# A change to a kernel

A Trainium2 kernel in Tile for eight cores. Each change is traced through the code before it is run; then its result is given, and at the end why.

## The inputs

From the reference program:

~~~python
D_MODEL = 1024
BATCH = 1
SEQ = 1024
DEPTH = 2
N_CONV_LAYERS = DEPTH // 2
N_ATTN_LAYERS = DEPTH - N_CONV_LAYERS
N_HEADS = 8
HEAD_DIM = D_MODEL // (2 * N_HEADS)
V_HEAD_DIM = 2 * HEAD_DIM
CONV_WIDTH = 31
FFN_CONV_WIDTH = 3
D_FF = ((8 * D_MODEL // 3 + 255) // 256) * 256
N_BUCKETS = 32
MAX_DISTANCE = 128
MAX_EXACT = N_BUCKETS // 2
Q_BLOCK = 128
EPS = 1e-6
kernel_name = "yoco_conformer_diffattn_hybrid"
_drawn_inputs = setup_float32
def setup_float32(seed: int = 0) -> dict:
    key = jax.random.key(0)
    ks = jax.random.split(key, 25)
    f32 = jnp.float32
    def nrm(k, shape, s):
        return jax.random.normal(k, shape, f32) * s
    D, F, H, A, Bn = D_MODEL, D_FF, N_HEADS, N_CONV_LAYERS, N_ATTN_LAYERS
    return {
        "x": nrm(ks[0], (BATCH, SEQ, D), 1.0),
        "c": nrm(ks[1], (BATCH, D), 1.0),
        "mod_w": nrm(ks[2], (DEPTH, D, 6 * D), D ** -0.5),
        "mod_b": nrm(ks[3], (DEPTH, 6 * D), 0.02),
        "norm_g": 1.0 + nrm(ks[4], (DEPTH, 4, D), 0.05),
        "cm_w1": nrm(ks[5], (A, D, 2 * D), D ** -0.5),
        "cm_b1": nrm(ks[6], (A, 2 * D), 0.02),
        "cm_dw": nrm(ks[7], (A, CONV_WIDTH, D), CONV_WIDTH ** -0.5),
        "cm_dwb": nrm(ks[8], (A, D), 0.02),
        "cm_ln_g": 1.0 + nrm(ks[9], (A, D), 0.05),
        "cm_ln_b": nrm(ks[10], (A, D), 0.02),
        "cm_w2": nrm(ks[11], (A, D, D), D ** -0.5),
        "cm_b2": nrm(ks[12], (A, D), 0.02),
        "kv_norm_g": 1.0 + nrm(ks[13], (D,), 0.05),
        "w_k": nrm(ks[14], (D, H * 2 * HEAD_DIM), D ** -0.5),
        "w_v": nrm(ks[15], (D, H * V_HEAD_DIM), D ** -0.5),
        "w_q": nrm(ks[16], (Bn, D, H * 2 * HEAD_DIM), D ** -0.5),
        "lam": nrm(ks[17], (Bn, 4, HEAD_DIM), 0.1),
        "subln_g": 1.0 + nrm(ks[18], (Bn, V_HEAD_DIM), 0.05),
        "w_o": nrm(ks[19], (Bn, H * V_HEAD_DIM, D), (H * V_HEAD_DIM) ** -0.5),
        "rel_bias": nrm(ks[20], (N_BUCKETS, H), 0.5),
        "ffn_w_in": nrm(ks[21], (DEPTH, D, 2 * F), D ** -0.5),
        "ffn_dw": nrm(ks[22], (DEPTH, FFN_CONV_WIDTH, 2 * F), FFN_CONV_WIDTH ** -0.5),
        "ffn_dwb": nrm(ks[23], (DEPTH, 2 * F), 0.02),
        "ffn_w_out": nrm(ks[24], (DEPTH, F, D), F ** -0.5),
    }
def setup_float32(seed=0):
    import zlib
    import numpy as np
    out = dict(_drawn_inputs(seed))
    spreads = {}
    factors = {'cm_b1': 4.677, 'cm_ln_b': 3.483, 'lam': 3.822, 'ffn_dwb': 3.51}
    for name, (base, spread) in spreads.items():
        noise = np.random.default_rng([zlib.crc32(name.encode()), seed]).standard_normal(out[name].shape)
        drawn = base * np.exp(spread * noise) if base else spread * noise
        out[name] = __import__('jax').numpy.asarray(drawn.astype(out[name].dtype))
    for name, factor in factors.items():
        out[name] = (out[name] * factor).astype(out[name].dtype)
    return out
def setup_inputs():
    return {k: jnp.asarray(v).astype(jnp.bfloat16) for k, v in setup_float32(0).items()}
~~~

## The kernel

This version passes the check below. Parts that the changes do not touch are left out, as marked.

~~~python
import math
import numpy as np
import concourse.bass as bass
from concourse import mybir
from concourse.libnrt import PhysicalAddress
from concourse.replica_groups import get_dma_mask_from_physical, logical_to_physical_core_id
BF = mybir.dt.bfloat16
I32 = mybir.dt.int32
F32 = mybir.dt.float32
ACTF = mybir.ActivationFunctionType
ALU = mybir.AluOpType
AX = mybir.AxisListType
D = 1024
S = 1024
KT = 8
P = 128
F = 2816
NJ = 22
EPS = 1e-6
GROUPS = [list(range(8))]
ALL = ("core_a", "core_b", "hbm")
def input_shard_spec():
    return {
        "x": (None, ALL, None),
        "c": (None, ALL),
        "mod_w": (None, ALL, None),
        "cm_dw": (None, None, ALL),
        "cm_dwb": (None, ALL),
        "w_k": (None, ALL),
        "w_v": (None, ALL),
        "w_q": (None, None, ALL),
        "rel_bias": (None, ALL),
    }
def _bucket(n):
    if n < 16:
        return n
    large = 16 + int(
        np.float32(np.log(np.float32(n) / np.float32(16)))
        / np.float32(math.log(128 / 16))
        * np.float32(16)
    )
    return min(large, 31)
def _bias_onehot():
    oh = np.zeros((32, 384), np.float32)
    mask = np.zeros((1, 384), np.float32)
    for m in range(384):
        n = 255 - m
        if n < 0:
            mask[0, m] = -1e30
        else:
            oh[_bucket(n), m] += 1.0
            oh[31, m] -= 1.0
    return oh, mask
def kernel(tc, ins, outs):
# ... lines 55 to 62 left out
    tscr = nc.dram_tensor("bias_scratch", [1, 384], BF)
    lam_init = 0.8 - 0.6 * math.exp(-0.3)
    pid = nc.partition_id()
    V = nc.vector
    A = nc.scalar
    G = nc.gpsimd
    PE = nc.tensor
    def act(out, in_, func, **kw):
        return A.activation(out, in_, func, **kw)
    with tc.sbuf_pool(name="const", bufs=1) as cp, tc.sbuf_pool(name="wts", bufs=1) as wp, tc.sbuf_pool(
        name="work", bufs=1
    ) as sp:
        conv_guard = tc.sbuf_pool(name="convp", bufs=1)
        cvp = conv_guard.__enter__()
        x_rows = sp.tile([P, D], BF, name="x_rows")
        nc.sync.dma_start(out=x_rows[:], in_=ins["x"][0, :, :])
        ident = cp.tile([P, P], BF, name="ident")
        A.dma_start(out=ident[:], in_=ident_d[:, :])
        c_col = cp.tile([P, 1], BF, name="c_col")
        A.dma_start(out=c_col[:], in_=ins["c"][0:1, :].rearrange("o p -> p o"))
        mw_et = wp.tile([P, 2048], BF, name="mw_e", tag="ffnw", bufs=12)
        mw_e = mw_et[:]
        nc.sync.dma_start(out=mw_e, in_=ins["mod_w"][0, :, 0:2048])
        vA = cp.tile([P, P], BF, name="vA")
        vB = cp.tile([P, P], BF, name="vB")
        vM = cp.tile([96, P], BF, name="vM")
        dwx = cp.tile([32, 4, 32], BF, name="dwx")
        V.memset(dwx[:, 0, :], 0.0)
        def rows(ap, n):
            return ap.rearrange("(r p) -> r p", p=P)
        A.dma_start(out=vA[0:64, :], in_=ins["norm_g"][:, :, :].rearrange("l i (k p) -> (l i k) p", p=P))
        A.dma_start(out=vM[:], in_=ins["mod_b"][:, :].rearrange("l (r p) -> (l r) p", p=P))
        dw0 = ins["cm_dw"][0, :, :]
        dwt, dwo = dw0.tensor, dw0.offset
        G.dma_start(out=vA[66:67, :], in_=ins["cm_dwb"][0:1, :])
        for i in range(4):
            n = 8 if i else 7
            o = dwo + (i - 1) * P if i else dwo + 3 * P
            G.dma_start(out=dwx[32 - 4 * n : 32, i, :], in_=bass.AP(dwt, o, [[4 * P, n], [32, 4], [1, 32]]))
        w1x = wp.tile([P, 2, KT, 256], BF, name="w1x", tag="ffnw", bufs=12)
        w1, w1s = w1x[:, 0], w1x[:, 1]
        for h in range(2):
            nc.sync.dma_start(
                out=w1[:, :, h * P : (h + 1) * P],
                in_=ins["cm_w1"][0, :, bass.ds(pid * P + h * D, P)].rearrange("(k p) c -> p k c", p=P),
            )
        nc.sync.dma_start(
            out=vA[64:66, :], in_=ins["cm_b1"][0, :].rearrange("(h c) -> h c", h=2)[:, bass.ds(pid * P, P)]
        )
        ones = cp.tile([P, P], BF, name="ones")
        V.memset(ones[:], 1.0)
        onesf = cp.tile([1, P], F32, name="onesf")
        V.memset(onesf[:], 1.0)
        nhalf = cp.tile([P, 8], F32, name="nhalf")
        V.memset(nhalf[:], -0.5)
        identf = cp.tile([P, P], F32, name="identf")
        V.tensor_copy(identf[:], ident[:])
        def behind(ins, first):
            tc.add_manual_dep(
                ins.ins,
                first.ins.name,
                mybir.DependencyInfo(mybir.DependencyClass.NoSync, mybir.DependencyReason.DATA),
                reason="bank opener",
            )
        def behind_(ins, first):
            behind(ins, first)
            return ins
        scr = cp.tile([8, 8], BF, name="gate_scr")
        def gate(src):
            gate.n += 1
            return nc.sync.dma_start(out=scr[gate.n : gate.n + 1, 0:2], in_=src)
        gate.n = -1
        def load(g, out, in_):
            d = nc.sync.dma_start(out=out, in_=in_)
            behind(d, g)
            return d
        win = [[None] * 11, [None] * 11]
        wout = [[None] * 6, [None] * 6]
        def ffn_load(gate, l, lo, hi, part=(0, 1)):
            last = gate
            for c in range(lo, hi):
                if c < 11:
                    t = win[l][c]
                    if t is None:
                        t = wp.tile([P, KT, 512], BF, name=f"win{l}_{c}", tag="ffnw", bufs=12)
# ... lines 148 to 154 left out
                else:
                    c -= 11
                    n = 4 if c < 5 else 2
                    t = wp.tile([P, 4, D], BF, name=f"wout{l}_{c}", tag="ffnw", bufs=12)
# ... lines 159 to 167 left out
        def bcast_collective(out, inp, pat, kind):
            with tc.collective(replica_groups=GROUPS, shared_outs=[out], sems=1) as cc:
                (recv,) = cc.sems
                inc = cc.remote_dma_broadcast_einops(out, inp, remote_sem=recv, **{kind: pat})
                cc.wait_inc(recv, inc, acquire=[out])
        grep = cp.tile([P, D], F32, name="grep")
        def gather(parts):
            with tc.collective(replica_groups=GROUPS, shared_outs=[p[0] for p in parts], sems=len(parts)) as cc:
                incs = [
                    cc.remote_dma_broadcast_einops(o, i, remote_sem=r, **{(k or ["repeat"])[0]: pat})
                    for (o, i, pat, *k), r in zip(parts, cc.sems)
                ]
                for p, n, r in zip(parts, incs, cc.sems):
                    cc.wait_inc(r, n, acquire=[p[0]])
        def rstd_col(ss, n, name):
            w = ss.shape[1]
            r = sp.tile([P, w], F32, name=f"r_{name}", tag="rc", bufs=4)
            V.tensor_scalar(r[:], ss, 1.0 / n, EPS, ALU.mult, ALU.add)
            return powhalf(r, w, name)
        def powhalf(r, w, name):
            y = sp.tile([P, w], F32, name=f"y_{name}", tag="ryc", bufs=4)
            powhalf.last = G.tensor_tensor(y[:], r[:, 0:w], nhalf[:, 0:w], ALU.pow)
            return y
        def spread(dst, col):
            return PE.matmul(dst, col.broadcast_to([P, P]), identf[:], start=True, stop=True)
        def gain_spread(dst, Gc, h, first):
            if Gc.name not in gain_spread.done:
                hl_ = cp.tile([P, 2, 8], BF, name=f"hl_{Gc.name}")
# ... lines 196 to 199 left out
            for j in range(4):
                for i in range(2):
                    m = PE.matmul(
                        dst[:, j * P : (j + 1) * P],
                        hl_[:, i, h * 4 + j : h * 4 + j + 1].broadcast_to([P, P]),
                        ident[:],
                        start=(i == 0),
                        stop=(i == 1),
# ... lines 208 to 212 left out
        def bc(ap2, n):
            return ap2.unsqueeze(1).broadcast_to([P, n, P])
        uT = cvp.tile([P, 31 + S], BF, name="uT")
        V.memset(uT[:, 0:31], 0.0)
        x4 = cvp.tile([P, 4, 1052], BF, name="x4")
        t4 = cvp.tile([P, 32, 32], BF, name="t4")
        with tc.psum_pool(name="psA", bufs=1, reuse_waits="tile") as pp:
            ssq = sp.tile([P, 1], F32, name="ssq")
            junk = sp.tile([P, D], BF, name="junk", tag="big", bufs=2)
            V.scalar_tensor_tensor(junk[:], x_rows[:], 1.0, x_rows[:], ALU.mult, ALU.mult, accum_out=ssq[:])
            xms0 = sp.tile([P, 2], F32, name="xms0")
            V.tensor_scalar(xms0[:, 0:1], ssq[:], 1.0 / D, EPS, ALU.mult, ALU.add)
            rs0 = powhalf(xms0, 1, "x0")
            behind(G.tensor_scalar(xms0[:, 1:2], xms0[:, 0:1], -1.0, EPS, ALU.mult, ALU.add), powhalf.last)
            xn = sp.tile([P, D], BF, name="xn_rows", tag="big", bufs=2)
            xnT = sp.tile([P, KT, P], BF, name="xnT0", tag="xnT", bufs=2)
            for h in range(2):
                V.tensor_scalar(xn[:, h * 512 : (h + 1) * 512], x_rows[:, h * 512 : (h + 1) * 512], rs0[:, 0:1], None, ALU.mult)
                pt = pp.tile([P, 4, P], F32, name="pt", tag="a", bufs=4)
                for j in range(4):
                    lastp = PE.matmul(pt[:, j, :], xn[:, (h * 4 + j) * P : (h * 4 + j + 1) * P], ident[:], start=True, stop=True)
                lastc = V.tensor_copy(xnT[:, h * 4 : h * 4 + 2, :], pt[:, 0:2, :])
                act(xnT[:, h * 4 + 2 : h * 4 + 4, :], pt[:, 2:4, :], ACTF.Copy)
            cact = cp.tile([P, 1], BF, name="cact")
            act(cact[:], c_col[:], ACTF.Silu)
            pm = pp.tile([P, 512], F32, name="pm_e", tag="b", bufs=2)
            for t in range(16):
                PE.matmul(pm[:, t : t + 1], mw_e[:, t * P : (t + 1) * P], cact[:], start=True, stop=True)
            mpe = cp.tile([P, 16], F32, name="mpe")
            V.tensor_copy(mpe[:], pm[:, 0:16])
            mge = cp.tile([P, 8, 16], F32, name="mge")
            xg = [sp.tile([P, 8, 2, P], BF, name=f"xg0_{h}", tag=f"xg{h}", bufs=1) for h in range(4)]
            gather(
                [(mge[:], mpe[:], "R p f -> S p R f")]
                + [(xg[h][:], xnT[:, 2 * h : 2 * h + 2, :], "R p k f -> S p R k f") for h in range(4)]
            )
            pv = pp.tile([P, 512], F32, name="pv", tag="b", bufs=2)
            behind(PE.matmul(pv[:, 0:67], vA[0:67, :], ident[0:67, 0:67], start=True, stop=True), lastp)
            PE.matmul(pv[:, 67:163], vM[:], ident[0:96, 0:96], start=True, stop=True)
            pvl = PE.matmul(pv[:, 163:195], dwx[:].rearrange("r i c -> r (i c)"), ident[0:32, 0:32], start=True, stop=True)
            cA = cp.tile([P, 195], F32, name="cA")
            act(cA[:], pv[:, 0:195], ACTF.Copy)
            ng = lambda l, i: cA[:, (l * 4 + i) * 8 : (l * 4 + i) * 8 + 8]
            dwbc = cA[:, 66:67]
            mb = cA[:, 67:163]
            dcl = cA[:, 163:195]
            M = cp.tile([P, 96], F32, name="M")
            V.tensor_reduce(M[:, 0:16], mge[:].rearrange("p r t -> p t r"), AX.X, ALU.add)
            V.tensor_tensor(M[:, 0:16], M[:, 0:16], mb[:, 0:16], ALU.add)
            mv = lambda l, s: M[:, l * 48 + s * 8 : l * 48 + s * 8 + 8]
            Am0 = cp.tile([P, 8], F32, name="Am0")
            V.scalar_tensor_tensor(Am0[:], mv(0, 1), 1.0, ng(0, 0), ALU.add, ALU.mult)
            shb0 = cp.tile([P, 8], BF, name="shb0")
            V.tensor_copy(shb0[:], mv(0, 0))
            for k in range(KT):
                if k % 2 == 0:
                    w1l = V.tensor_scalar(w1s[:, k, :], w1[:, k, :], Am0[:, k : k + 1], None, ALU.mult)
                else:
                    act(w1s[:, k, :], w1[:, k, :], ACTF.Copy, scale=Am0[:, k : k + 1])
            msk = cp.tile([P, 32], F32, name="msk")
            V.tensor_reduce(msk[:], ident[:].rearrange("p (i m) -> p m i", i=4), AX.X, ALU.add)
            tt4 = V.tensor_tensor(
                t4[:],
                msk[:].unsqueeze(1).broadcast_to([P, 32, 32]),
                dcl.unsqueeze(2).broadcast_to([P, 32, 32]),
                ALU.mult,
            )
            behind(tt4, w1l)
            wm = pp.tile([P, 512], F32, name="warm0", tag="a", bufs=4)
            for _ in range(16):
                behind(PE.matmul(wm[:, 0:P], ident[:], ones[:], start=True, stop=True), pvl)
            pu = {}
            for h in range(4):
                for s in range(2):
                    for m in (1, 0):
                        if h == 0:
                            pu[s, m] = pp.tile([P, 512], F32, name=f"pu{s}{m}", tag="a", bufs=4)
# ... lines 290 to 298 left out
                if h == 0:
                    pb = pp.tile([P, 512], F32, name="pb", tag="b", bufs=2)
                    for hh in range(2):
                        for k in range(KT):
                            m = PE.matmul(
                                pb[:, hh : hh + 1], w1[:, k, hh * P : (hh + 1) * P], shb0[:, k : k + 1], start=(k == 0), stop=(k == 7)
                            )
                            behind(m, pul)
                    bab = cp.tile([P, 2], F32, name="bab")
                    V.tensor_tensor(bab[:], pb[:, 0:2], cA[:, 64:66], ALU.add)
            g1 = gate(xg[0][0:1, 0, 0, 0:2])
            lnb_rows = [("cm_ln_g", 0), ("cm_ln_b", 8)]
            mwr = wp.tile([P, 4096], BF, name="mwr", tag="ffnw", bufs=12)
            for h in range(2):
                load(g1, mwr[:, h * 2048 : (h + 1) * 2048], ins["mod_w"][0, :, 2048 + h * 2048 : 4096 + h * 2048])
            w2 = wp.tile([P, KT, D], BF, name="w2", tag="wo")
            def w2_load(k):
                return load(g1, w2[:, k : k + 2, :], ins["cm_w2"][0, k * P : (k + 2) * P, :].rearrange("(k p) c -> p k c", p=P))
            w2_load(0)
            w2_load(2)
            gp = G.tensor_copy(cp.tile([1, 2], BF, name="gp")[:], xg[0][0:1, 0, 0, 0:2])
            def side_load(out, in_):
                behind(G.dma_start(out, in_), gp)
# ... lines 322 to 325 left out
            anti = cp.tile([P, P], BF, name="anti")
            side_load(anti[:], anti_d[:, :])
            oh = cp.tile([32, 384], BF, name="oh")
            side_load(oh[:], oh_d[:, :])
            mrow = cp.tile([1, 384], F32, name="mrow")
            side_load(mrow[:], mask_d[:, :])
            lamr = cp.tile([1, 256], BF, name="lamr")
            side_load(lamr[:], ins["lam"][0:1, :, :].rearrange("o a b -> o (a b)"))
            b2row = cp.tile([1, D], BF, name="b2row")
            side_load(b2row[:], ins["cm_b2"][0:1, :])
            w2_load(4)
            vF = cp.tile([88, 4, P], BF, name="vF")
# ... lines 338 to 340 left out
            relc = cp.tile([32, 1], BF, name="relc")
            load(g1, relc[:], ins["rel_bias"][:, :])
            ffn_load(gl, 0, 0, 1)
            cu = cvp.tile([P, S], BF, name="cu")
            for s in range(2):
                th = cvp.tile([P, 512], BF, name="th", tag="th", bufs=2)
                act(th[:], pu[s, 1][:], ACTF.Sigmoid, bias=bab[:, 1:2])
                m = V.scalar_tensor_tensor(uT[:, 31 + s * 512 : 31 + (s + 1) * 512], pu[s, 0][:], bab[:, 0:1], th[:], ALU.add, ALU.mult)
                if s:
                    behind(m, dvl)
                dvl = m
                lo, hi = (0, 540) if s == 0 else (540, 1052)
                for g in range(4):
                    for i in range(4):
# ... lines 355 to 357 left out
                        if e in (3, 7, 11, 15):
                            act(dst, src, ACTF.Copy)
                        elif e in (1, 6, 9):
                            G.tensor_copy(dst, src)
# ... lines 362 to 366 left out
            pm2 = pp.tile([P, 512], F32, name="pm_r", tag="b", bufs=2)
            for t in range(32):
                pml = PE.matmul(pm2[:, t : t + 1], mwr[:, t * P : (t + 1) * P], cact[:], start=True, stop=True)
            wm = pp.tile([P, 512], F32, name="warmc", tag="a", bufs=4)
            for _ in range(14):
                behind(PE.matmul(wm[:, 0:P], ident[:], ones[:], start=True, stop=True), pml)
            mpr = cp.tile([P, 32], F32, name="mpr")
            behind(V.tensor_copy(mpr[:], pm2[:, 0:32]), dvl)
            mgr = cp.tile([P, 8, 32], F32, name="mgr")
            for s in range(2):
                pcs = pp.tile([P, 512], F32, name=f"pc{s}", tag="b", bufs=2)
                for q in range(8):
                    for g in range(4):
# ... lines 380 to 386 left out
                        )
                cul = act(cu[:, s * 512 : (s + 1) * 512], pcs[:], ACTF.Identity, bias=dwbc)
            cg = sp.tile([P, KT, P], BF, name="cg", tag="xg0", bufs=1)
            gather(
# ... lines 391 to 395 left out
            pf = pp.tile([P, 512], F32, name="pf", tag="b", bufs=2)
            for i in range(4):
                PE.matmul(pf[:, i * 88 : (i + 1) * 88], vF[:, i, :], ident[0:88, 0:88], start=True, stop=True)
            PE.matmul(pf[:, 352:377], vB[0:25, :], ident[0:25, 0:25], start=True, stop=True)
            cF = cp.tile([P, 377], F32, name="cF")
            V.tensor_copy(cF[:], pf[:, 0:377])
            pbias = pp.tile([1, 384], F32, name="pbias", tag="b", bufs=2)
            PE.matmul(pbias[:], relc[:], oh[:], start=True, stop=True)
            trow = cp.tile([1, 384], BF, name="trow")
            V.tensor_tensor(trow[:], pbias[:], mrow[:], ALU.add)
            brev = cp.tile([P, 256], BF, name="brev")
            lp = cp.tile([1, 2, 64], F32, name="lp")
            lv = lamr[:].rearrange("o (a b c) -> o a b c", a=2, b=2)
            behind(V.tensor_tensor(lp[:], lv[:, :, 0, :], lv[:, :, 1, :], ALU.mult), dvl)
            ls = cp.tile([1, 2], F32, name="ls")
            V.tensor_reduce(ls[:], lp[:], AX.X, ALU.add)
            Gm, Af, Gf = {}, {}, {}
            def gains(l, lo, src, first):
                w = src.shape[2]
                T = V.tensor_tensor
                behind(V.tensor_reduce(M[:, lo : lo + w], src.rearrange("p r t -> p t r"), AX.X, ALU.add), first)
                T(M[:, lo : lo + w], M[:, lo : lo + w], mb[:, lo : lo + w], ALU.add)
                for dst, s, i in ((Gm, 2, 1), (Gf, 5, 3)):
                    dst[l] = cp.tile([P, 8], F32, name=f"G{s}_{l}")
                    T(dst[l][:], mv(l, s), ng(l, i), ALU.mult)
                Af[l] = cp.tile([P, 8], F32, name=f"Af_{l}")
                if l:
                    V.scalar_tensor_tensor(Af[l][:], mv(l, 4), 1.0, ng(l, 2), ALU.add, ALU.mult)
            lng, lnb, kvg, subg = (cF[:, 352:360], cF[:, 360:368], cF[:, 368:376], cF[:, 376:377])
            sqc = sp.tile([P, KT, P], BF, name="sqc", tag="big", bufs=2)
# ... lines 426 to 429 left out
            pst = pp.tile([P, 2], F32, name="pst", tag="b", bufs=2)
            wm = pp.tile([P, 512], F32, name="warm1", tag="a", bufs=4)
            def busy(n, m):
                for _ in range(n):
                    m = behind_(PE.matmul(wm[:, 0:P], ident[:], ones[:], start=True, stop=True), m)
                return m
            for i, t in enumerate((cg, sqc)):
# ... lines 437 to 439 left out
            mo = cvp.tile([P, 2], F32, name="mo")
            V.tensor_scalar(mo[:, 0:1], pst[:, 0:1], 1.0 / D, None, ALU.mult)
            V.tensor_scalar(mo[:, 1:2], pst[:, 1:2], 1.0 / D, EPS, ALU.mult, ALU.add)
            var = cvp.tile([P, 1], F32, name="var")
            V.scalar_tensor_tensor(var[:], mo[:, 0:1], mo[:, 0:1], mo[:, 1:2], ALU.mult, ALU.subtract)
            V.tensor_scalar(var[:], var[:], -1.0, EPS, ALU.mult, ALU.max)
            lrs = powhalf(var, 1, "ln")
            ln_pow = powhalf.last
            mu = pp.tile([P, P], F32, name="mu", tag="c", bufs=2)[:]
            musp = spread(mu, mo[:, 0:1])
            musp = busy(11, musp)
            lrb = pp.tile([P, P], F32, name="lrb", tag="c", bufs=2)[:]
            lnsp = spread(lrb, lrs[:])
            lnsp = busy(4, lnsp)
            ctr = sp.tile([P, KT, P], F32, name="ctr", tag="f32t", bufs=1)
            ctn = cvp.tile([P, KT, P], F32, name="ctn")
            act_u = sp.tile([P, KT, P], BF, name="act_u", tag="xg1", bufs=1)
# ... lines 457 to 459 left out
            for h in range(2):
                ks = slice(h * 4, h * 4 + 4)
                for k in range(h * 4, h * 4 + 4):
                    lctn = V.scalar_tensor_tensor(ctn[:, k, :], ctr[:, k, :], lng[:, k : k + 1], lrb, ALU.mult, ALU.mult)
                    lsil = act(act_u[:, k, :], ctn[:, k, :], ACTF.Silu, bias=lnb[:, k : k + 1])
            gains(0, 16, mgr[:], lctn)
            behind(V.scalar_tensor_tensor(Af[0][:], mv(0, 4), 1.0, ng(0, 2), ALU.add, ALU.mult), lctn)
        conv_guard.__exit__(None, None, None)
        hg = [cp.tile([P, 9, 16], BF, name=f"hg{l}") for l in range(2)]
        for l in range(2):
            V.memset(hg[l][:, 0, :], 0.0)
        CH = ((0, 512), (512, 768), (768, 1024))
        def rowproj(pp, src, wt, nk, x, bias_row=None, outer=0, rms_only=False, mid=None):
            y = [pp.tile([P, 512], F32, name=f"yr{c}", tag="gv", bufs=4) for c in range(3)]
            yg = sp.tile([P, D], F32, name="yg", tag="f32t", bufs=1)
            jk = [sp.tile([P, D], BF, name=f"jk{i}", tag="big", bufs=2) for i in range(2)]
            st = sp.tile([P, 3, 3], F32, name="st", tag="rst", bufs=2)
            tot = sp.tile([P, 3], F32, name="tot", tag="rtot", bufs=2)
            def mm(k, c):
                lo, hi = CH[c]
                return PE.matmul(y[c][:, 0 : hi - lo], src(k), wt(k, lo, hi), start=(k == 0 and bias_row is None), stop=(k == nk - 1))
            if bias_row is not None:
                for c, (lo, hi) in enumerate(CH):
                    PE.matmul(y[c][:, 0 : hi - lo], ones[0:1, :], bias_row[:, lo:hi], start=True, stop=False)
            for k in range(outer):
                for c in range(3):
# ... lines 486 to 489 left out
            def on_a(m):
                nonlocal la
                if la is not None:
                    behind(m, la)
                la = m
            def sg(c):
                lo, hi = CH[c]
                on_a(act(jk[0][:, lo:hi], yg[:, lo:hi], ACTF.Square, scale=D**-0.5, accum_out=st[:, c, 1:2]))
            def early_sum():
                G.tensor_scalar(tot[:, 0:1], st[:, 0, 0:1], st[:, 1, 0:1], EPS, ALU.add, ALU.add)
            ym = {}
            def step(kind, c):
# ... lines 502 to 504 left out
                if kind == "s":
                    on_a(act(jk[0][:, lo:hi], yc, ACTF.Square, scale=D**-0.5, accum_out=st[:, c, 0:1]))
                    return
                if kind == "y":
                    m = ym[c] = V.tensor_tensor(yg[:, lo:hi], yc, grep[:, lo:hi], ALU.mult)
                else:
                    m = V.scalar_tensor_tensor(
                        jk[1][:, lo:hi], yg[:, lo:hi], 2.0 / D, x[:, lo:hi], ALU.mult, ALU.mult, accum_out=st[:, c, 2:3]
                    )
                if lv is not None:
# ... lines 515 to 530 left out
        def proj():
            pass
        def warm(pp, n, first, shape=[P, P], tag="gv", on=None):
            w = pp.tile(shape, F32, name="warm", tag=tag, bufs=4)
            if on is not None:
                m = PE.matmul(w[:, 0:16], ident[:], on, start=True, stop=True)
                behind(m, first)
                first = m
            for _ in range(n):
                m = PE.matmul(w[:, 0:P], ident[:], ones[:], start=True, stop=True)
                behind(m, first)
            return m
        def gain_rows(pp, Gc, first, tag="st"):
            out = []
            for h in range(2):
                pg = pp.tile([P, 512], F32, name="pg", tag=tag, bufs=4)
                m = gain_spread(pg, Gc, h, first)
                out.append(pg)
            return out, m
        def stats(pr, xms, name):
            yg, st, tot, _, la, lv, _ = pr
            r = sp.tile([P, 1], F32, name=f"r_{name}", tag="rc", bufs=4)
# ... lines 553 to 556 left out
            tp = sp.tile([P, 1], F32, name=f"tp_{name}", tag="cf", bufs=2)
            behind(G.tensor_tensor(tot[:, 1:3], st[:, 0, 1:3], st[:, 1, 1:3], ALU.add), powhalf.last)
            G.tensor_scalar(tp[:], tot[:, 1:2], rs[:], tot[:, 2:3], ALU.mult, ALU.add)
            def new_rms(lv):
                v = sp.tile([P, 1], F32, name=f"v_{name}", tag="vv1", bufs=2)
                behind(V.scalar_tensor_tensor(v[:], st[:, 2, 1:2], rs[:, 0:1], st[:, 2, 2:3], ALU.mult, ALU.add), lv)
                V.tensor_scalar(v[:], v[:], tp[:, 0:1], rs[:, 0:1], ALU.add, ALU.mult)
                lv = V.tensor_scalar(v[:], v[:], xms[:, 1:2], xms[:, 0:1], ALU.max, ALU.add)
                return powhalf(v, 1, f"{name}2"), lv
            return rs, new_rms, lv
        def residual(pp, pr, x, xms, name, filler):
# ... lines 568 to 570 left out
            xn = sp.tile([P, D], F32, name=f"x_{name}", tag="xr", bufs=2)
            xb = sp.tile([P, D], BF, name=f"xb_{name}", tag="big", bufs=2)
            pt = []
            for h in range(2):
# ... lines 575 to 578 left out
                if h == 0:
                    r2, lv = new_rms(lv)
            behind(act(xb[:, 0:384], xn[:, 0:384], ACTF.Copy, scale=r2[:, 0:1]), la)
            for lo, hi in ((384, 512), (512, 1024)):
                m = V.tensor_scalar(xb[:, lo:hi], xn[:, lo:hi], r2[:, 0:1], None, ALU.mult)
                behind(m, lv)
                lv = m
            for h in range(2):
                p = pp.tile([P, 4, P], F32, name="ptx", tag="st", bufs=4)
# ... lines 588 to 592 left out
        def mean_sq(x, name, first):
            jk = sp.tile([P, D], BF, name="jk2", tag="big", bufs=2)
            xm = sp.tile([P, 2], F32, name=f"xm_{name}", tag="xms", bufs=2)
            mean_sq.act = behind_(act(jk[:], x[:], ACTF.Square, accum_out=xm[:, 0:1]), first)
            G.tensor_scalar(xm[:, 0:1], xm[:, 0:1], 1.0 / D, EPS, ALU.mult, ALU.add)
            G.tensor_scalar(xm[:, 1:2], xm[:, 0:1], -1.0, EPS, ALU.mult, ALU.add)
            return xm
        def ffn(pp, l, pr, x, xms, parts):
            with tc.sbuf_pool(name=f"ffnp{l}", bufs=1, reuse_waits="tile") as fp:
                return ffn_body(pp, fp, l, pr, x, xms, parts)
        def ffn_body(pp, fp, l, pr, x, xms, parts):
            sh = mv(l, 3)
            ht = fp.tile([P, KT, 130], BF, name=f"ht{l}", tag="ht", bufs=1)
            hx = fp.tile([P, KT, 2], F32, name=f"hx{l}", tag="hx", bufs=1)
            hl = fp.tile([P, KT, 2], BF, name=f"hl{l}", tag="hl", bufs=1)
            pgs = []
            def filler(first):
                g, m = gain_rows(pp, Gf[l], warm(pp, 4, first))
                pgs.extend(g)
                return warm(pp, 12, m)
            x, pt, lv, lt = residual(pp, pr, x, xms, f"h{l}", filler)
            def sv(m):
                nonlocal lv
                behind(m, lv)
                lv = m
                return m
# ... lines 619 to 640 left out
            u2 = fp.tile([P, NJ, P], BF, name=f"u2_{l}", tag="u2", bufs=1)
# ... lines 642 to 644 left out
            def gated(j, first):
                sg = fp.tile([P, P], F32, name="sg", tag="sg", bufs=3)
                m = act(sg[:], gated.tt[:, 0, :], ACTF.Silu)
                behind(m, first)
                G.tensor_tensor(u2[:, j, :], sg[:], gated.tt[:, 1, :], ALU.mult)
                return m
            for j in range(NJ):
                c, o = j // 2, (j % 2) * P
                pu = pp.tile([P, 2, 130], F32, name="pgv", tag="gv", bufs=4)
# ... lines 654 to 667 left out
                tt = fp.tile([P, 2, P], F32, name="tt", tag="tt", bufs=3)
# ... lines 669 to 688 left out
            mw1 = [wp.tile([P, 4096 - 2048 * i], BF, name=f"mw1_{i}", tag="ffnw", bufs=12) for i in range(2)]
# ... lines 690 to 693 left out
            mp1 = cp.tile([P, 48], F32, name="mp1")
            le = cp.tile([1, 2], F32, name="le")
            def hook(first):
                pm1 = pp.tile([P, 512], F32, name="pm_1", tag="st", bufs=4)
                first = warm(pp, 8, first)
                for t in range(48):
                    m = PE.matmul(pm1[:, t : t + 1], mw1[t // 32][:, (t % 32) * P : (t % 32 + 1) * P], cact[:], start=True, stop=True)
                    behind(m, first)
                c = act(mp1[:], pm1[:, 0:48], ACTF.Copy)
                e = act(le[:], ls[:], ACTF.Exp)
                behind(e, y[4])
                behind(c, e)
                return warm(pp, 6, m)
            xb = sp.tile([P, KT, P], BF, name="xb_a", tag="xnT", bufs=2)
# ... lines 708 to 719 left out
        def final(pp, fp, pr, x):
            yg = pr[0]
            rs, _, lv = stats(pr, None, "fin")
            PC = ((0, 256), (256, 512), (512, 768), (768, 1024))
            xo = [fp.tile([P, hi - lo], BF, name=f"xo{lo}") for lo, hi in PC]
            fin = [sp.tile([P, 8, 256], BF, name=f"fin{h}", tag=f"xg{h}", bufs=1) for h in range(4)]
# ... lines 726 to 754 left out
        with tc.psum_pool(name="psB", bufs=1, reuse_waits="tile") as pp:
            def first_gain(first):
                for h, pg in enumerate(gain_rows(pp, Gm[0], first)[0]):
                    behind(act(grep[:, h * 512 : h * 512 + 512], pg[:], ACTF.Copy), lsil)
# ... lines 759 to 762 left out
            mg1 = cp.tile([P, 8, 48], F32, name="mg1")
            xg = [sp.tile([P, 8, 2, P], BF, name=f"xg1_{h}", tag=f"xg{h}", bufs=1) for h in range(4)]
# ... lines 765 to 768 left out
        wq = wp.tile([P, KT, P], BF, name="wq")
        wk = wp.tile([P, KT, P], BF, name="wk")
        wv = wp.tile([P, KT, P], BF, name="wv")
# ... lines 772 to 777 left out
        wo = wp.tile([P, KT, D], BF, name="wo", tag="wo")
# ... lines 779 to 781 left out
        oT = ap_.tile([P, S], BF, name="oT")
        so = cp.tile([P, 1], F32, name="so")
        dsil = cp.tile([P, 1], F32, name="dsil")
        epsc = cp.tile([P, 1], F32, name="epsc")
        V.memset(epsc[:], EPS)
        oq = ap_.tile([P, 8, P], BF, name="oq")
        oss = ap_.tile([P, 8], F32, name="oss")
        with tc.psum_pool(name="psC", bufs=1, reuse_waits="tile") as pp:
            lastof = {}
            def seq(e, m):
                if e in lastof:
                    behind(m, lastof[e])
                lastof[e] = m
                return m
            nlam = cp.tile([1, 1], F32, name="nlam")
            wqs = wp.tile([P, KT, P], BF, name="wqs")
            behind(V.tensor_tensor(nlam[:], le[:, 1:2], le[:, 0:1], ALU.subtract), xbl)
            def fold(t, d, col, va=None, aa=None):
                for k in range(KT):
                    if k % 2:
                        fold.a = act(d[:, k, :], t[:, k, :], ACTF.Copy, scale=col[:, k : k + 1])
                        behind(fold.a, aa or proj.last_act)
                    else:
                        m = V.tensor_scalar(d[:, k, :], t[:, k, :], col[:, k : k + 1], None, ALU.mult)
                        behind(m, va or xbl)
                return m
            gains(1, 48, mg1[:], fold(wk, wk, kvg))
            Am1 = cp.tile([P, 8], F32, name="Am1")
            V.scalar_tensor_tensor(Am1[:], mv(1, 1), 1.0, ng(1, 0), ALU.add, ALU.mult)
            V.tensor_scalar(Am1[:], Am1[:], 0.125, None, ALU.mult)
            shb1 = cp.tile([P, 8], BF, name="shb1")
# ... lines 813 to 819 left out
            bq = cp.tile([P, 1], F32, name="bq")
            nlamc = cp.tile([P, 1], F32, name="nlamc")
            kT = ap_.tile([P, S], BF, name="kT")
            qT = ap_.tile([P, S], BF, name="qT")
            vv = ap_.tile([P, KT, P], BF, name="vv")
            pkq, pv_, op_ = {}, {}, {}
            def qk(h, i, wt):
                if h == 0:
                    pkq[i] = pp.tile([P, S], F32, name=f"pkq{i}", tag="s", bufs=3)
                for s in range(2):
                    for k in range(h * 2, h * 2 + 2):
                        seq("pe", PE.matmul(
                            pkq[i][:, s * 512 : (s + 1) * 512], wt[:, k, :], xg[h][:, s * 4 : s * 4 + 4, k % 2, :], start=(k == 0), stop=(k == 7)
                        ))
            def vproj(h, ss=(0, 1)):
                for s in ss:
                    if h == 0:
                        pv_[s] = pp.tile([P, 4, P], F32, name="pvv", tag="pa", bufs=2)
# ... lines 838 to 851 left out
            pbl = pp.tile([P, S], F32, name="pbl", tag="s", bufs=3)
# ... lines 853 to 857 left out
            nid = cp.tile([P, P], F32, name="nid")
# ... lines 859 to 871 left out
            ORDER = (7, 1, 5, 3, 6, 4, 2, 0)
# ... lines 873 to 875 left out
            def score(qb, c):
                n = (qb + 1) * P
                b = st.setdefault(qb, Q())
                if c == 0:
                    b.s, b.mx, b.p = [], [], []
                    b.l = ap_.tile([P, 2], F32, name="l", tag="l", bufs=4)
                s_ = pp.tile([P, S], F32, name=f"s{c}", tag="s", bufs=3)
# ... lines 883 to 899 left out
            def rowmax(qb, c):
                b, n = st[qb], (qb + 1) * P
                mx = ap_.tile([P, 1], F32, name="mx", tag="mx", bufs=4)
                seq("v", V.tensor_reduce(mx[:], b.s[c][:, 0:n], AX.X, ALU.max, negate=True))
                b.mx.append(mx)
            def expo(qb, c):
                b, n = st[qb], (qb + 1) * P
                pr = ap_.tile([P, S], BF, name=f"pr{c}", tag="pr", bufs=5)
                seq("a", act(pr[:, 0:n], b.s[c][:, 0:n], ACTF.Exp, bias=b.mx[c][:], accum_out=b.l[:, c : c + 1]))
                b.p.append(pr)
            def diag(qb):
                b = st[qb]
                b.dg = ap_.tile([P, 2, P], BF, name="dg", tag="dg", bufs=2)
                rl = ap_.tile([P, 2], F32, name="rl", tag="rl", bufs=4)
                seq("v", V.reciprocal(rl[:], b.l[:]))
                e, eng = ("v", V) if qb in ORDER[5:] else ("g", G)
                seq(e, eng.tensor_scalar(b.dg[:, 1, :], nid[:], rl[:, 1:2], None, ALU.mult))
                seq("v", V.tensor_scalar(b.dg[:, 0, :], ident[:], rl[:, 0:1], None, ALU.mult))
            def mix(qb, spare=None):
                b = st[qb]
                b.aT = ap_.tile([P, KT, P], BF, name="aT", tag="aT", bufs=2)
                b.pa = []
                for g in range(0, qb + 1, 4):
                    m = min(4, qb + 1 - g)
                    pa = pp.tile([P, 4, P], F32, name="pa", tag="pa", bufs=2) if spare is None else spare
# ... lines 925 to 930 left out
            def evac(qb, part):
                b = st[qb]
                for g, m, pa in b.pa:
                    if part == "a" and g == 0:
                        seq("a", act(b.aT[:, g : g + m, :], pa[:, 0:m, :], ACTF.Copy))
                    if part == "v" and g or part == "v0":
                        seq("v", V.tensor_copy(b.aT[:, g : g + m, :], pa[:, 0:m, :]))
            def copy_out(qb):
                seq("v", V.tensor_copy(oq[:, ORDER.index(qb), :], st[qb].po[:, 0:P]))
            def value(qb, out=True):
                b = st[qb]
                b.po = pp.tile([P, 512], F32, name="po", tag="pa", bufs=2)
                for kb in range(qb + 1):
                    seq("pe", PE.matmul(b.po[:, 0:P], b.aT[:, kb, :], vv[:, kb, :], start=(kb == 0), stop=(kb == qb)))
                if out:
                    copy_out(qb)
            def sumsq(qb):
                i = ORDER.index(qb)
                jk = ap_.tile([P, P], BF, name="jk", tag="jk", bufs=1)
                seq("a", act(jk[:], oq[:, i, :] if i < 6 else st[qb].po[:, 0:P], ACTF.Square, accum_out=oss[:, i : i + 1]))
            orow = {}
            def head_rms(lo, hi):
                r = sp.tile([P, hi - lo], F32, name=f"r_o{lo}", tag="rc", bufs=4)
                seq("v", V.tensor_scalar(r[:], oss[:, lo:hi], 1.0 / P, EPS, ALU.mult, ALU.add))
                orow[lo] = powhalf(r, hi - lo, f"o{lo}")
            ods = {}
            def head_scale(lo, hi):
                m = hi - lo
                od = ap_.tile([P, m, P], BF, name="od", tag="od" if m > 2 else "dg", bufs=1 if m > 2 else 2)
                for i in range(lo, hi):
                    seq("v", V.tensor_scalar(od[:, i - lo, :], ident[:], orow[lo][:, i - lo : i - lo + 1], None, ALU.mult))
                ods[lo] = od
            def head_out(lo, hi):
                od = ods[lo]
                if lo == 4:
                    head_out.t = pp.tile([P, 8, P], F32, name="pot", tag="s", bufs=3)
                pot = spare[:, 4:8, :] if lo != 4 else head_out.t
                par = ORDER[lo] % 2
                v = oT[:].rearrange("p (a b f) -> p a b f", b=2, f=P)[:, :, par, :]
                for i in range(lo, hi):
                    seq("pe", PE.matmul(pot[:, ORDER[i] // 2, :], oq[:, i, :], od[:, i - lo, :], start=True, stop=True))
                a = sorted(ORDER[i] // 2 for i in range(lo, hi))
                sl = slice(a[0], a[-1] + 1)
                return seq("a", act(v[:, sl, :], pot[:, sl, :], ACTF.Copy, scale=so[:, 0:1]))
# ... lines 975 to 1028 left out
            spare = pp.tile([P, 8, P], F32, name="spare", tag="s", bufs=3)
# ... lines 1030 to 1047 left out
            pg = pp.tile([P, S], F32, name="pg", tag="s", bufs=3)
            def busy(n):
                for _ in range(n):
                    seq("pe", PE.matmul(pg[:, 512:S], ident[:], kT[:, 0:512], start=True, stop=True))
            def next_gain(h):
                seq("pe", gain_spread(pg[:, h * 512 : h * 512 + 512], Gm[1], h, lastof["pe"]))
            def take_gain(h):
                seq("a", act(grep[:, h * 512 : h * 512 + 512], pg[:, h * 512 : h * 512 + 512], ACTF.Copy))
# ... lines 1056 to 1070 left out
        og = sp.tile([P, KT, P], BF, name="og", tag="xg0", bufs=1)
# ... lines 1072 to 1079 left out
~~~

## The check

Each version is built for the chip and then run in the instruction-level simulator with its race detector on. The run must end, and the outputs must be finite and agree with the reference within bounds. A version can fail by a data race, a semaphore race, a deadlock, NaN or inf, wrong values, a read of memory that it has not written, or a refusal by the build. The simulator fills memory that was never written with NaN and refuses most reads of bytes that still belong to an earlier tile. Tile gives a tile its slot at its first write; tiles of one tag take their slots in the order in which the code first writes them, while other ready work may be reordered; a deadlock over slots is found when the kernel is built.

## Change 1, to the kernel above

~~~diff
--- before.py
+++ after.py
@@ -115,6 +115,8 @@
         V.memset(onesf[:], 1.0)
         nhalf = cp.tile([P, 8], F32, name="nhalf")
         V.memset(nhalf[:], -0.5)
+        dtab = cp.tile([P, 1], F32, name="dtab")
+        act(dtab[:], nhalf[:, 0:1], ACTF.Silu)
         identf = cp.tile([P, P], F32, name="identf")
         V.tensor_copy(identf[:], ident[:])
         def behind(ins, first):
@@ -217,13 +219,30 @@
         x4 = cvp.tile([P, 4, 1052], BF, name="x4")
         t4 = cvp.tile([P, 32, 32], BF, name="t4")
         with tc.psum_pool(name="psA", bufs=1, reuse_waits="tile") as pp:
-            ssq = sp.tile([P, 1], F32, name="ssq")
+            ssq = sp.tile([P, 2], F32, name="ssq")
             junk = sp.tile([P, D], BF, name="junk", tag="big", bufs=2)
-            V.scalar_tensor_tensor(junk[:], x_rows[:], 1.0, x_rows[:], ALU.mult, ALU.mult, accum_out=ssq[:])
+            act(junk[:, 512:D], x_rows[:, 512:D], ACTF.Square, scale=D**-0.5, accum_out=ssq[:, 1:2])
+            V.scalar_tensor_tensor(
+                junk[:, 0:512], x_rows[:, 0:512], 1.0 / D, x_rows[:, 0:512], ALU.mult, ALU.mult, accum_out=ssq[:, 0:1]
+            )
             xms0 = sp.tile([P, 2], F32, name="xms0")
-            V.tensor_scalar(xms0[:, 0:1], ssq[:], 1.0 / D, EPS, ALU.mult, ALU.add)
+            V.tensor_scalar(xms0[:, 0:1], ssq[:, 0:1], ssq[:, 1:2], EPS, ALU.add, ALU.add)
             rs0 = powhalf(xms0, 1, "x0")
             behind(G.tensor_scalar(xms0[:, 1:2], xms0[:, 0:1], -1.0, EPS, ALU.mult, ALU.add), powhalf.last)
+            cact = cp.tile([P, 1], BF, name="cact")
+            act(cact[:], c_col[:], ACTF.Silu)
+            pm = pp.tile([P, 512], F32, name="pm_e", tag="b", bufs=2)
+            for t in range(16):
+                PE.matmul(pm[:, t : t + 1], mw_e[:, t * P : (t + 1) * P], cact[:], start=True, stop=True)
+            mpe = cp.tile([P, 16], F32, name="mpe")
+            V.tensor_copy(mpe[:], pm[:, 0:16])
+            pva = pp.tile([P, 512], F32, name="pva", tag="b", bufs=2)
+            PE.matmul(pva[:, 0:64], vA[0:64, :], ident[0:64, 0:64], start=True, stop=True)
+            pvm = PE.matmul(pva[:, 64:160], vM[:], ident[0:96, 0:96], start=True, stop=True)
+            cA = cp.tile([P, 160], F32, name="cA")
+            act(cA[:], pva[:, 0:160], ACTF.Copy)
+            ng = lambda l, i: cA[:, (l * 4 + i) * 8 : (l * 4 + i) * 8 + 8]
+            mb = cA[:, 64:160]
             xn = sp.tile([P, D], BF, name="xn_rows", tag="big", bufs=2)
             xnT = sp.tile([P, KT, P], BF, name="xnT0", tag="xnT", bufs=2)
             for h in range(2):
@@ -233,29 +252,19 @@
                     lastp = PE.matmul(pt[:, j, :], xn[:, (h * 4 + j) * P : (h * 4 + j + 1) * P], ident[:], start=True, stop=True)
                 lastc = V.tensor_copy(xnT[:, h * 4 : h * 4 + 2, :], pt[:, 0:2, :])
                 act(xnT[:, h * 4 + 2 : h * 4 + 4, :], pt[:, 2:4, :], ACTF.Copy)
-            cact = cp.tile([P, 1], BF, name="cact")
-            act(cact[:], c_col[:], ACTF.Silu)
-            pm = pp.tile([P, 512], F32, name="pm_e", tag="b", bufs=2)
-            for t in range(16):
-                PE.matmul(pm[:, t : t + 1], mw_e[:, t * P : (t + 1) * P], cact[:], start=True, stop=True)
-            mpe = cp.tile([P, 16], F32, name="mpe")
-            V.tensor_copy(mpe[:], pm[:, 0:16])
             mge = cp.tile([P, 8, 16], F32, name="mge")
             xg = [sp.tile([P, 8, 2, P], BF, name=f"xg0_{h}", tag=f"xg{h}", bufs=1) for h in range(4)]
             gather(
                 [(mge[:], mpe[:], "R p f -> S p R f")]
                 + [(xg[h][:], xnT[:, 2 * h : 2 * h + 2, :], "R p k f -> S p R k f") for h in range(4)]
             )
-            pv = pp.tile([P, 512], F32, name="pv", tag="b", bufs=2)
-            behind(PE.matmul(pv[:, 0:67], vA[0:67, :], ident[0:67, 0:67], start=True, stop=True), lastp)
-            PE.matmul(pv[:, 67:163], vM[:], ident[0:96, 0:96], start=True, stop=True)
-            pvl = PE.matmul(pv[:, 163:195], dwx[:].rearrange("r i c -> r (i c)"), ident[0:32, 0:32], start=True, stop=True)
-            cA = cp.tile([P, 195], F32, name="cA")
-            act(cA[:], pv[:, 0:195], ACTF.Copy)
-            ng = lambda l, i: cA[:, (l * 4 + i) * 8 : (l * 4 + i) * 8 + 8]
-            dwbc = cA[:, 66:67]
-            mb = cA[:, 67:163]
-            dcl = cA[:, 163:195]
+            pv = pp.tile([P, P], F32, name="pv", tag="c", bufs=2)
+            behind(PE.matmul(pv[:, 0:3], vA[64:67, :], ident[64:67, 64:67], start=True, stop=True), lastp)
+            pvl = PE.matmul(pv[:, 3:35], dwx[:].rearrange("r i c -> r (i c)"), ident[0:32, 0:32], start=True, stop=True)
+            cB = cp.tile([P, 35], F32, name="cB")
+            act(cB[:], pv[:, 0:35], ACTF.Copy)
+            dwbc = cB[:, 2:3]
+            dcl = cB[:, 3:35]
             M = cp.tile([P, 96], F32, name="M")
             V.tensor_reduce(M[:, 0:16], mge[:].rearrange("p r t -> p t r"), AX.X, ALU.add)
             V.tensor_tensor(M[:, 0:16], M[:, 0:16], mb[:, 0:16], ALU.add)
@@ -305,7 +314,7 @@
                             )
                             behind(m, pul)
                     bab = cp.tile([P, 2], F32, name="bab")
-                    V.tensor_tensor(bab[:], pb[:, 0:2], cA[:, 64:66], ALU.add)
+                    V.tensor_tensor(bab[:], pb[:, 0:2], cB[:, 0:2], ALU.add)
             g1 = gate(xg[0][0:1, 0, 0, 0:2])
             lnb_rows = [("cm_ln_g", 0), ("cm_ln_b", 8)]
             mwr = wp.tile([P, 4096], BF, name="mwr", tag="ffnw", bufs=12)
~~~

### Trace

1. The diff, hunk by hunk.
 - Constants: new tile `dtab` [128,1] F32, written by a ScalarE Silu of `nhalf[:, 0:1]`.
 - Row statistics: `ssq` widens to [128,2]. ScalarE squares columns 512:1024 into column 1, VectorE takes 0:512 into column 0, and `xms0` adds the two columns.
 - `cact`, `pm_e` (tag "b") and `mpe` move ahead of the row transposes.
 - New `pva` (tag "b") receives `vA[0:64]` in columns 0:64 and `vM` in 64:160. `cA` shrinks to 160 columns, and `ng` and `mb` follow.
 - `pv` becomes [128,128] on tag "c". Columns 0:3 come from `vA[64:67]`, 3:35 from `dwx`; `cB` [128,35] holds the copy, and `dwbc` and `dcl` are cut from it.
 - `bab` adds `cB[:, 0:2]` in place of `cA[:, 64:66]`.

2. `act(dtab[:], nhalf[:, 0:1], ACTF.Silu)`. Who writes `nhalf` first? `V.memset(nhalf[:], -0.5)` stands two lines above on VectorE, and Tile generates the cross-engine wait from that access. Silu(-0.5) is finite. No printed line reads `dtab`, so nothing downstream can change.

3. Is the mean square still right? ScalarE computes Square(x · D**-0.5) = (x/32)² = x²/1024 and accumulates 512 elements into `ssq[:, 1:2]`. VectorE computes (x · 1/1024) · x over the other 512 into `ssq[:, 0:1]`. Then `V.tensor_scalar(xms0[:, 0:1], ssq[:, 0:1], ssq[:, 1:2], EPS, ALU.add, ALU.add)` yields sum/D + EPS, the same quantity as before. A [P,1] operand as the first scalar with an immediate second is legal; both are F32. `junk` is written in disjoint halves, 0:512 and 512:1024, and both `ssq` columns are written before the add, with tracked dependencies. Values hold.

4. Tag "big", bufs=2: the first writes are still `junk`, then `xn_rows`, then later tiles. No tile was added, so slot rotation is unchanged.

5. Moved `cact`: it reads `c_col`, filled by an ACT-queue DMA near the top. `pm_e` trip t=0 reads `mw_e[:, 0:128]` into column 0, t=7 reads 896:1024 into column 7, t=15 reads 1920:2048 into column 15; 16 columns, all copied into `mpe`. `mw_e` was loaded before. The gather still comes after `mpe` and `xnT`. Could PE be stuck? It waits only for input DMAs and `cact`; nothing there depends on the later transposes.

6. PSUM space. Tags "a" 4 + "b" 2 + "c" 2 = 8 banks of 2 KiB, exactly the 8 available, and "c" already existed for `mu` and `lrb`. Tag "b" order: `pm_e` slot 0, `pva` slot 1, `pb` slot 0 after the `mpe` copy, `pm_r` slot 1 after the `cA` copy. Tag "c" order: `pv`, `mu`, `lrb`; `lrb` takes the slot of `pv`, whose last printed reader is the `cB` copy, long before. No cycle of slot waits appears.

7. Index remap. `pva` 0:64 = 64 `norm_g` rows; `ng(1,3)` = 56:64 is inside. `mb = cA[:, 64:160]` is 96 columns, matching `vM` [96,128]. `pv` 0:3 holds rows 64, 65 (`cm_b1`) and 66 (`cm_dwb`): `cB[:, 0:2]` is the bias pair, `cB[:, 2:3]` is `dwbc`, `cB[:, 3:35]` is 32 columns of `dwx`. Before, these were 64:66, 66:67 and 163:195. All agree. Left-out lines that might read `cA` past 160 cannot be judged here.

8. Readiness of `vA[64:67]`: row 66 from `G.dma_start(out=vA[66:67, :], ...)`, rows 64:66 from the sync DMA. Both precede the matmul in the code, so the read is covered. `ident[64:67, 64:67]` is the 3×3 identity block starting on the same partition 64; a start of 64 is one of the permitted row positions (0/32/64/96). The product is [128,3], the transposed rows. The operand is legal.

9. `pva`: are its two matmuls in conflict? `vA[0:64]` occupies array rows from 0 to 63, `vM` rows 0 to 95. Both include row group 0, so they do not sit on disjoint row tiles. The old `pv` group (67, 96 and 32 rows, all starting at 0) had the same property. This closes for `pva`.

10. `pv`: the same question.
 `PE.matmul(pv[:, 0:3], vA[64:67, :], ident[64:67, 64:67], ...)` contracts 3 rows at start partition 64, so it runs in row group 64–95.
 `PE.matmul(pv[:, 3:35], dwx[:]..., ident[0:32, 0:32], ...)` contracts 32 rows at partition 0, so it runs in row group 0–31.
 The row groups are disjoint. Both outputs span partitions 0–127, hence all four quadrants, and `pv` is one tile: 35 × 4 = 140 bytes in a single 2 KiB bank.
 The Trainium skill's page on PSUM states that different row tiles may not access one bank at the same time, that the ISA does not restrict it, and that software must synchronise; measured, such writes raise a collision or give silently wrong results. The TensorE page says that tiles on distinct row groups run concurrently, starting about 4 ns apart.

11. Does anything order these two? The `behind(...)` on the first is a NoSync edge from `lastp`, which only places it after an earlier matmul. The second has no `behind` at all. Tile's bank tracking gives two TensorE instructions queue order only, and that is not enough across row tiles. `cB` waits for both, but neither waits for the other. The semaphore waits for `dwx` DMAs on the second concern its inputs, not completion of the first. Disjoint columns do not help: the rule is by bank × quadrant. PE completion in program order does not separate the write windows, as they can overlap before completion. The suspicion stands: an unordered pair of writes into one bank.

12. Is the pair new? In the old code every matmul into `pv` started at partition 0. The printed matmuls into other shared banks also start at 0: `pf` uses 88 and 25 rows, and `pst`, `pb` and `pm_r` show nothing at 64. So `vA[64:67]` introduces the only row tile off 0 seen here.

13. `start=True` on both: clearing of bits over the bank does not hurt, since neither accumulates further. Values would be right if the writes did not overlap.

14. Weighing. Steps 2 to 9 close. Steps 10 and 11 leave one fault, present in every build because both instructions and their shared tile are fixed and no line orders them. With a race detector on, the expected first failure is a PSUM bank conflict between the two `pv` writes. The residual doubt is whether the detector models row tiles for so small a pair.

Verdict before the run: it fails with a data race (chance of passing: 18 in 100).

### Result

The version failed with a data race.

~~~text
concourse.bass_interp.WorkerRaceCondition: Worker process crashed during simulation: 1 (exit code 1), 2 (exit code 1), 3 (exit code 1), 4 (exit code 1), 5 (exit code 1), 6 (exit code 1), 7 (exit code 1), 8 (exit code 1)
Worker 1 raised bass_rust.PsumBankConflict: PSUM bank conflict (core 0): PE WRITE(pv_227) and the earlier PE WRITE(pv_227) both use PSUM bank 6, partitions 0-31, and nothing orders them: the earlier instruction is PE instruction #54 and engine PE is only synchronized with PE instructions through #32. PSUM collision: two Tensor Engine matmuls from different row tiles (stationary operands at SBUF partitions 64 and 0, tiling mode 32x128) write the same PSUM bank quadrant (partitions 0-127 and 0-127) without ordering. The PE array runs different row tiles of one tiling mode concurrently; on trn2 t [cut]
Prior Instruction I-228 :  PE Matmult out=[dt.float32@pv_227_set:[[128, 128], [1, 3]]] in=[dt.bfloat16@ident_115_set+8256:[[128, 3], [1, 3]], dt.bfloat16@vA_121_set+8192:[[128, 3], [1, 128]]] start_tensor_calc=True stop_tensor_calc=True tile_size=(32, 128) tile_position=(64, 0) ldweights=False  layer=timed_kernel
Current Instruction I-229 :  PE Matmult out=[dt.float32@pv_227_set+3:[[128, 128], [1, 32]]] in=[dt.bfloat16@ident_115_set:[[128, 32], [1, 32]], dt.bfloat16@dwx_124_set:[[128, 32], [1, 128]]] start_tensor_calc=True stop_tensor_calc=True tile_size=(32, 128) tile_position=(0, 0) ldweights=False  update:S[PE_88]+=2 layer=timed_kernel
Prior Instruction Traceback:
File "kernel.py", line 262, in kernel
behind(PE.matmul(pv[:, 0:3], vA[64:67, :], ident[64:67, 64:67], start=True, stop=True), lastp)
~~~

## Trying a fix

Steps 10 and 11 found it: the two `pv` writes of `PsumBankConflict`, I-228 at tile position (64, 0) and I-229 at (0, 0), share bank 6 unordered; PE is synchronized only through #32, not #54. The repair starts `vA`'s contraction at partition 0. The message is cut.

~~~diff
--- before.py
+++ after.py
@@ -260,5 +260,5 @@
             )
             pv = pp.tile([P, P], F32, name="pv", tag="c", bufs=2)
-            behind(PE.matmul(pv[:, 0:3], vA[64:67, :], ident[64:67, 64:67], start=True, stop=True), lastp)
+            behind(PE.matmul(pv[:, 0:3], vA[0:67, :], ident[0:67, 64:67], start=True, stop=True), lastp)
             pvl = PE.matmul(pv[:, 3:35], dwx[:].rearrange("r i c -> r (i c)"), ident[0:32, 0:32], start=True, stop=True)
             cB = cp.tile([P, 35], F32, name="cB")
~~~

Contracting 67 rows from partition 0 with `ident[0:67, 64:67]` still picks rows 64, 65 and 66, since every other product is a finite value times zero. The 67-row and 32-row pair from partition 0 stood in one bank in the passing kernel. The DMAs of all 67 rows are tracked, and no space is added. The remaining risk is a left-out line reading `cA` past column 160, or a later fault that this one hid; both look small. Chance of passing: 89 in 100.

The patched version passed the check.

The run confirms that the 67-row contraction from partition 0 closes the conflict and gives accepted values; the patched version was not run on a chip. This is a cure: both matmuls now include row group 0. It adds no wait between the two matmuls, and the split of `pva` and `pv` stays. Given up is the three-row operand: the first `pv` matmul also needs the `norm_g` rows, which `pva` reads anyway.

## Why change 1 failed

The deciding rule stands in the Trainium skill's PSUM page: two TensorE writes from different row tiles of one tiling mode may not be in one bank and quadrant together, and software must order them.

Before the change the three matmuls into `pv` (67, 96 and 32 rows) all started at partition 0, which protected them.

A chip would be exposed too: the page measured error 1004 at 4 or more columns per matmul and wrong sums at 1-2. The pair of 3 and 32 columns was not run.

The trace in hindsight. Steps 10 and 11 decided it, and both hold.

Recounted: 35 columns × 4 = 140 bytes; tags "a", "b" and "c" take 4 + 2 + 2 = 8 banks, and bank 6 fits tag "c".

Step 12 rested partly on left-out lines, since the matmuls into `pst` are not printed.

The doubt in step 14, whether the detector models row tiles for so small a pair, is settled: it reports 3 columns against 32. Step 7's doubt about unseen readers of `cA` past 160 is settled too: the patched version keeps the 160 columns and passes. No second fault showed.

To carry over. When a change slices a matmul's operands at a nonzero start partition, compare its row tile and tiling mode with every other matmul into the same PSUM bank and quadrant; disjoint columns and queue order do not separate different row tiles of one tiling mode.
